# A change to a kernel

A Trainium2 kernel in raw Bass. Each change is traced through the code before it is run; then its result is given, and at the end why.

## The inputs

From the reference program:

~~~python
D_MODEL = 1024
BATCH = 1
SEQ = 512
DEPTH = 2
GRID_W = 64
CTX_LEN = 256
EPS = 1e-6
N_BRANCH = 4
BR_W = 512
CONV_K = 31
RET_HEADS = 4
RET_DIM = BR_W // RET_HEADS
MLSTM_HEADS = 4
MLSTM_DIM = BR_W // MLSTM_HEADS
MLSTM_CONV_K = 3
MLSTM_GATES = 4 * MLSTM_HEADS
ATTN_HEADS = 8
ATTN_KV_HEADS = 2
ATTN_DIM = BR_W // ATTN_HEADS
WINDOW = 128
BLOCK = 128
CHUNK = 128
ROPE_BASE = 10000.0
NEG_INIT = -1e30
PEER_HEADS = 8
PEER_KEYS = 128
PEER_EXPERTS = PEER_KEYS * PEER_KEYS
PEER_QDIM = 256
PEER_TOPK = 16
PEER_TOKENS = 128
CONV_IN = 2 * BR_W
RET_IN = 4 * BR_W
MLSTM_IN = 4 * BR_W + MLSTM_GATES
ATTN_IN = ATTN_HEADS * ATTN_DIM + 2 * ATTN_KV_HEADS * ATTN_DIM
GATE_IN = N_BRANCH * D_MODEL
IN_SPLITS = (CONV_IN, RET_IN, MLSTM_IN, ATTN_IN, GATE_IN)
P_IN = CONV_IN + RET_IN + MLSTM_IN + ATTN_IN + GATE_IN
kernel_name = "hybrid_gated_dit_peer_block"
~~~

The reference program's inputs, by name, type and shape:

~~~text
x: float32 [1, 512, 1024]
c: float32 [1, 1024]
ctx: float32 [1, 256, 1024]
c_ctx: float32 [1024]
mod_w: float32 [2, 1024, 6144]
mod_b: float32 [2, 6144]
norm1_g: float32 [2, 1024]
norm2_g: float32 [2, 1024]
w_in: float32 [2, 1024, 10000]
conv_w: float32 [2, 31, 512]
conv_b: float32 [2, 512]
conv_ln_g: float32 [2, 512]
conv_ln_b: float32 [2, 512]
ret_decay: float32 [2, 2, 4]
mlstm_conv_w: float32 [2, 3, 1024]
mlstm_conv_b: float32 [2, 1024]
mlstm_gate_b: float32 [2, 4, 4]
attn_sink: float32 [2, 8]
w_branch: float32 [2, 4, 512, 1024]
w_out: float32 [2, 1024, 1024]
peer_wq: float32 [2, 1024, 2048]
peer_keys: float32 [2, 2, 128, 128]
peer_u: float32 [2, 16384, 1024]
peer_v: float32 [2, 16384, 1024]
final_g: float32 [1024]
~~~

## The kernel

This version passes the check below. Parts that the changes do not touch are left out, as marked.

~~~python
from contextlib import ExitStack
import numpy as np
import concourse.bass as bass
from concourse import mybir
P = 128
D = 1024
KD = D // P
CTX, LAT = 256, 512
TOK = CTX + LAT
NB = TOK // P
CB = CTX // P
DEPTH = 2
GRID_W = 64
BR = 512
BB = BR // P
# ... lines 16 to 19 left out
NEG = -1e30
HEADS, TOPK, KEYS = 8, 16, 128
EXPERTS = KEYS * KEYS
SLOTS = HEADS * TOPK
NSCORE = 2 * HEADS * KEYS
P_IN = 10000
C_CONV_A, C_CONV_G = 0, 512
C_RQ, C_RK, C_RV, C_RG = 1024, 1536, 2048, 2560
C_MQ, C_MK, C_MV, C_MO, C_MG = 3072, 3584, 4096, 4608, 5120
C_AQ, C_AK = 5136, 5648
# ... lines 30 to 35 stand in the diff
URING, VRING, DRING = 8, 8, 8
F32 = mybir.dt.float32
U32 = mybir.dt.uint32
ALU = mybir.AluOpType
ACT = mybir.ActivationFunctionType
AX = mybir.AxisListType.X
SEG_CTX, SEG_LAT = (0, CTX), (CTX, LAT)
def out_segs(l):
    return [SEG_CTX, SEG_LAT] if l < DEPTH - 1 else [SEG_LAT]
def out_blocks(l):
    return list(range(NB)) if l < DEPTH - 1 else list(range(CB, NB))
ALL_SEGS = [SEG_CTX, SEG_LAT]
CONST = {}
def const_table():
    parts, at = [], 0
    def put(name, a):
# ... lines 52 to 54 left out
        parts.append(a)
# ... lines 56 to 85 left out
    return np.concatenate(parts, axis=1)
# ... lines 87 to 118 left out
class Flow:
# ... lines 120 to 127 left out
    def done(self, ins, sem, step=None, by=1):
        ins.then_inc(self.sem(sem), by)
# ... lines 130 to 133 left out
    def at(self, *step):
        sem, value = self.known[step] if self.known else ("first_building", 1)
        return self.sem(sem), value
    def mark(self, step, sem):
        self.sem(sem)
        self.marks[step] = (sem, self.count[sem])
def build(nc, ins, out, known):
    ctx = ExitStack()
    with ctx:
        fl = Flow(nc, ctx, known)
        at = fl.at
# ... lines 145 to 153 left out
        YS = take(4 * BB * TOK)
        HT = take(KD * TOK)
        WR = take(RING * KD * W)
# ... lines 157 to 168 left out
        WRr = WR.rearrange("p (r n) -> p r n", r=RING)
# ... lines 170 to 181 left out
        SIL = small(KD * 2)
# ... lines 183 to 191 left out
        def work(*sizes):
            at, got = 0, []
            for n in sizes:
                got.append(WK[:, at:at + n])
                at += n
            assert at <= WKN, (at, WKN)
            return got
# ... lines 199 to 214 left out
        def mlstm_work():
# ... lines 216 to 221 left out
            return dict(Q=blocks4(q), K=blocks4(k), V=blocks4(v_, NB), pad=blocks4(pad, 2),
                        C=[a.rearrange("p (x h e) -> p x h e", x=2, h=NH) for a in (c_, c2)],
                        N=[blocks4(a, 2) for a in (n_, n2)], cols=blocks4(cols, NB),
                        m0=m0, bc=blocks4(bc, 2), em=bc[:, 0:TOK], gw=blocks4(bc[:, TOK:TOK + KD * P], KD),
# ... lines 226 to 229 left out
        def attn_work():
            q, k, v_, raw, s_, p_, pt, y = work(BB * TOK, TOK, NB * P, 2 * LAT, 2 * 5 * P, 2 * 5 * P, 2 * 5 * P, 2 * BR)
            return dict(Q=blocks4(q), K=k, V=blocks4(v_, NB), raw=blocks4(raw, 2), S=blocks4(s_, 2), P=blocks4(p_, 2),
                        PT=blocks4(pt, 2), Y=blocks4(y, 2))
        def merge_work():
            gs, prd, _, acc, ga, tmp = work(4 * LAT, LAT, NB * D - 5 * LAT, KD * TOK, 2 * D, 2 * W)
            return blocks4(acc, KD), blocks4(gs, 4), prd, ga, tmp
        def out_work():
            y = [YS[:, x * D:(x + 1) * D] for x in range(6)]
            return WK[:, 0:NB * D].rearrange("p (b d) -> p b d", b=NB), YS[:, 0:2 * D], YS[:, 2 * D:4 * D], y[4], y[5]
        def peer_work():
            (h2, ga, hb, iu, iv, gb, dots, ac, w_, dg, inx, gnx, s_, sv, si, sif, cand, cand2, cv, ci, cu, cf, i1, i2,
             ce, cs) = work(NB * D, 2 * D, D, SLOTS, SLOTS, SLOTS, SLOTS, SLOTS, SLOTS, DRING * P, SLOTS, SLOTS,
                            NSCORE, 256, 256, 256, 256, 256, SLOTS, SLOTS, SLOTS, SLOTS, SLOTS, SLOTS, SLOTS, HEADS)
            ring = [YS[:, x * D:(x + 1) * D] for x in range(12)] + [HT[:, x * D:(x + 1) * D] for x in range(4)]
# ... lines 245 to 250 left out
                        ci=blocks4(ci.bitcast(U32), HEADS), cu=cu.bitcast(U32), cf=cf, i1=i1, i2=i2,
                        ce=blocks4(ce, HEADS), csum=cs)
        w_in = ins["w_in"]
        modr = ins["mod_rows"]
        rowsd = ins["mlstm_rows"]
        def w_view(a, k):
            return a.rearrange("(k p) n -> p k n", p=P)
        PLAN = []
        def plan(name, parts):
            PLAN.append((name, parts))
# ... lines 261 to 268 stand in the diff
                return whole(v[:, :, c0:c0 + W])
            for h in range(2):
                plan(("conv_g", l, h), cols(C_CONV_G + h * W))
                plan(("conv_a", l, h), cols(C_CONV_A + h * W))
            for tag, c0 in (("rk", C_RK), ("rv", C_RV), ("rq", C_RQ), ("rg", C_RG),
                            ("mgate", None), ("mq", C_MQ), ("mk", C_MK), ("mv", C_MV), ("mo", C_MO)):
                if tag == "mgate":
                    plan((tag, l, 0), [(lambda w: w[:, 0:KD * 16].rearrange("p (k n) -> p k n", k=KD),
                                        v[:, :, C_MG:C_MG + 16])])
                    continue
                for h in range(2):
                    plan((tag, l, h), cols(c0 + h * W))
            plan(("akv", l, 0), cols(C_AK))
            for h in range(2):
                plan(("aq", l, h), [
                    ((lambda w, b=b, g=g: w[:, 0:KD * W].rearrange("p (k n) -> p k n", k=KD)
                      [:, :, b * P + g * AD:b * P + (g + 1) * AD]),
                     v[:, :, C_AQ + (g * 4 + 2 * h + b) * AD:C_AQ + (g * 4 + 2 * h + b + 1) * AD])
                    for b in range(2) for g in range(2)])
            for j in range(D // W):
                for i in range(4):
                    plan(("gate", l, j, i), cols(C_GATE + i * D + j * W))
                    plan(("branch", l, j, i), whole(w_view(ins["w_branch"][l, i], BB)[:, :, j * W:(j + 1) * W], BB))
            for j in range(D // W):
                plan(("out", l, j), whole(w_view(ins["w_out"][l], KD)[:, :, j * W:(j + 1) * W]))
            for part in range(2):
# ... lines 295 to 300 stand in the diff
                                             "peer")]
        stage_names.append("final")
        ENG = ("tensor", "vector", "scalar", "gpsimd")
        class Engine:
            def __init__(self, eng, name):
                self.eng, self.name, self.sem, self.first = eng, name, None, True
            def stage(self, s):
                if self.sem is not None:
                    self.finish()
                n = stage_names.index(s)
# ... lines 311 to 324 left out
            def step(self, *step):
                fl.count[self.sem] += 1
                if step:
                    fl.marks[step] = (self.sem, fl.count[self.sem])
                return fl.sem(self.sem), 1
# ... lines 330 to 334 left out
            def step(self):
                self.n += 1
                return fl.sem("route_steps"), 1
# ... lines 338 to 343 left out
        def bank_of(name):
            return banks[banks_of[name]]
        @block.tensor
        def _(eng):
            pe = Engine(eng, "tensor")
            mm = nc.tensor.matmul
            def bank(name):
                g = len(order)
                order.append(name)
                banks_of[name] = g % BANKS
                if g >= BANKS:
                    eng.wait_ge(*at("read", order[g - BANKS]))
                return banks[g % BANKS]
            def weight(name, k=KD):
                n = SLOT[name]
                eng.wait_ge(*at("loaded", name))
                return WRr[:, n % RING, 0:k * W].rearrange("p (k n) -> p k n", k=k)
            def used(name):
                fl.mark(("used", name), pe.sem)
            def project(tag, l, h, segs):
                w = weight((tag, l, h))
                for m in range(2):
                    for t0, n in segs:
                        b = bank((tag, l, 2 * h + m, t0))
                        for k in range(KD):
                            i = mm(b[:, 0:n], w[:, k, m * P:(m + 1) * P], HTk[:, k, t0:t0 + n],
                                   start=(k == 0), stop=(k == KD - 1))
                        i.then_inc(*pe.step("full", (tag, l, 2 * h + m, t0)))
                used((tag, l, h))
            def project_tok(tag, l, h, c0, n):
                w = weight((tag, l, h))
                for t in range(NB):
                    b = bank((tag + "_tok", l, h, t))
                    for k in range(KD):
                        i = mm(b[:, 0:n], HTk[:, k, t * P:(t + 1) * P], w[:, k, c0:c0 + n],
                               start=(k == 0), stop=(k == KD - 1))
                    i.then_inc(*pe.step("full", (tag + "_tok", l, h, t)))
            def rotate(tag, l, ms, perm, src):
                for m in ms:
                    b = bank((tag + "_rot", l, m))
                    eng.wait_ge(*at(tag + "_raw", l, m))
                    mm(b[:, :], const(perm), src(m), start=True, stop=True).then_inc(*pe.step("full", (tag + "_rot", l, m)))
            def norm_sums(tag, l, groups, y, sq, mean):
                for what, src in (("mean", y), ("var", sq)):
                    for t0, n in out_segs(l):
                        for g, blocks in enumerate(groups):
                            b = bank((tag, what, l, g, t0))
                            eng.wait_ge(*at(tag + "_" + what, l, g, t0))
                            for j, m in enumerate(blocks):
                                i = mm(b[:, 0:n], const(mean), src(m, t0, n), start=(j == 0), stop=(j == len(blocks) - 1))
                            i.then_inc(*pe.step("full", (tag, what, l, g, t0)))
            pe.stage("mod")
# ... lines 396 to 408 stand in the diff
                for t in range(NB):
                    for half in range(2):
                        b = bank(("xT", l, t, half))
                        eng.wait_ge(*at("xn", l, t))
                        for k in range(4):
                            i = nc.tensor.transpose(b[:, k * P:(k + 1) * P],
                                                    xn[t % 2][:, (half * 4 + k) * P:(half * 4 + k + 1) * P], ident)
                        i.then_inc(*pe.step("full", ("xT", l, t, half)))
                pe.stage(("ret", l))
                R = ret_work()
                CP, Y, SG, SQ, RS = conv_work()
# ... lines 420 to 425 left out
                for h in range(2):
                    project_tok("rv", l, h, 0, W)
                    used(("rv", l, h))
# ... lines 429 to 433 left out
                for c in range(NB):
                    b = bank(("rkT", l, c))
# ... lines 436 to 439 left out
                for d, chunks in ((0, scan_order(0)), (1, scan_order(1))):
                    for c in chunks[:-1]:
                        b = bank(("rS", l, d, c))
                        eng.wait_ge(*at("rkd", l, d, c))
                        for h in range(NH):
                            i = mm(b[:, h * P:(h + 1) * P], R["kd"][:, h, :], R["V"][:, c, h * P:(h + 1) * P],
# ... lines 446 to 469 left out
                M = mlstm_work()
# ... lines 471 to 538 left out
                A = attn_work()
# ... lines 540 to 620 left out
                def transposed(t):
                    for half in range(2):
# ... lines 623 to 627 left out
                        i.then_inc(*pe.step("full", ("hT", l, t, half)))
# ... lines 629 to 661 left out
                for b0, nb, base in peer_calls(l):
                    with eng.Fori(0, nb) as i:
                        for n in range(SLOTS):
# ... lines 665 to 668 left out
                            mm(banks[6][:, :], G["diag"][:, n % DRING, :], G["v"][n % VRING][:, 0:512],
                               start=(n == 0), stop=(n == SLOTS - 1))
                            mm(banks[7][:, :], G["diag"][:, n % DRING, :], G["v"][n % VRING][:, 512:1024],
# ... lines 672 to 675 left out
        def _(eng):
# ... lines 677 to 686 left out
                        fl.mark(("read", (tag, "mean", l, g, t0)), dv.sem)
# ... lines 688 to 697 left out
            def rope(tag, l, nb, cos, sin, raw, dst, between=lambda m: None):
                for m in range(nb):
                    eng.wait_ge(*at("full", (tag + "_rot", l, m)))
                    b = bank_of((tag + "_rot", l, m))
                    v.tensor_tensor(dst(m), raw(m), const(cos), ALU.mult).then_inc(*dv.step())
                    eng.wait_ge(*dv.latest())
                    v.tensor_tensor(raw(m), b[:, :], const(sin), ALU.mult).then_inc(*dv.step("read", (tag + "_rot", l, m)))
                    eng.wait_ge(*dv.latest())
                    v.tensor_tensor(dst(m), dst(m), raw(m), ALU.add).then_inc(*dv.step(tag + "_roped", l, m))
                    eng.wait_ge(*dv.latest())
# ... lines 708 to 723 stand in the diff
                xn = work(D, D)
                eng.wait_ge(*at("layer", l))
                for s in range(2):
                    v.scalar_tensor_tensor(SC1[:, s * KD:(s + 1) * KD], SC1[:, s * KD:(s + 1) * KD], 1.0,
                                                 par("n1g"), ALU.add, ALU.mult).then_inc(*dv.step())
                    eng.wait_ge(*dv.latest())
                fl.mark(("sc1", l), dv.sem)
                v.scalar_tensor_tensor(T8[0], LG, -1.0, LG, ALU.mult, ALU.max).then_inc(*dv.step("rabs", l))
                eng.wait_ge(*dv.latest())
# ... lines 733 to 737 left out
                for t in range(NB):
                    eng.wait_ge(*at("ssq", l, t))
                    v.tensor_scalar(RSQ[:, t:t + 1], SSQ[:, t:t + 1], 1.0 / D, EPS, ALU.mult, ALU.add).then_inc(*dv.step())
# ... lines 741 to 751 left out
                    for k in range(4):
                        kk = 4 + k
                        i = v.tensor_scalar(HTk[:, kk, t * P:(t + 1) * P], b[:, k * P:(k + 1) * P],
                                            SC1[:, s * KD + kk:s * KD + kk + 1], SH1[:, s * KD + kk:s * KD + kk + 1],
                                            ALU.mult, ALU.add)
                        i.then_inc(*dv.step())
                    fl.mark(("read", ("xT", l, t, 1)), dv.sem)
                dv.stage(("ret", l))
                R = ret_work()
                CP, Y, SG, SQ, RS = conv_work()
# ... lines 762 to 772 left out
                            v.tensor_tensor(CP[:, 2 * h + m, o:o + n], b[:, 0:n], SG[:, m, t0:t0 + n], ALU.mult).then_inc(*dv.step("read", ("conv_a", l, 2 * h + m, t0)))
                            eng.wait_ge(*dv.latest())
                    fl.mark(("conv_glu", l, h), dv.sem)
                def taps(h, t0, n):
                    cw, cb = par("conv_w"), par("conv_b")
                    o = pad_at(t0) - TAPS // 2
                    for j in range(TAPS):
                        for m in (2 * h, 2 * h + 1):
                            dst = Y[:, m, t0:t0 + n]
                            src = CP[:, m, o + j:o + j + n]
                            tap = cw[:, m * TAPS + j:m * TAPS + j + 1]
                            if j == 0:
                                v.tensor_scalar(dst, src, tap, cb[:, m:m + 1], ALU.mult, ALU.add).then_inc(*dv.step())
                            else:
                                eng.wait_ge(*dv.latest(1))
                                v.scalar_tensor_tensor(dst, src, tap, dst, ALU.mult, ALU.add).then_inc(*dv.step())
# ... lines 789 to 792 left out
                for h in range(NH):
# ... lines 794 to 798 left out
                    v.tensor_tensor(R["dec"][:, h, :], R["dec"][:, h, :], R["dtmp"][:, h, :], ALU.add).then_inc(*dv.step())
# ... lines 800 to 823 left out
                    v.tensor_copy(YSb[:, BB:2 * BB, c * P:(c + 1) * P], blocks4(b[:, :])).then_inc(*dv.step("read", ("ro", l, c)))
                    eng.wait_ge(*dv.latest())
                prev = None
                for d in range(2):
                    chunks = scan_order(d)
                    for n_, c in enumerate(chunks[:-1]):
                        if prev:
                            eng.wait_ge(*at("full", prev))
                        v.tensor_tensor(R["kd"], R["kt"][:, c, :].rearrange("p (h j) -> p h j", h=NH),
                                              KDEC[:, d * 4:d * 4 + 4].unsqueeze(2).to_broadcast([P, NH, P]), ALU.mult).then_inc(*dv.step("rkd", l, d, c))
# ... lines 834 to 839 left out
                            v.tensor_copy(new.rearrange("p h e -> p (h e)"), b[:, :]).then_inc(*dv.step("read", prev))
                            eng.wait_ge(*dv.latest())
                        else:
# ... lines 843 to 846 left out
                            v.tensor_tensor(new.rearrange("p h e -> p (h e)"), new.rearrange("p h e -> p (h e)"),
                                                 b[:, :], ALU.add).then_inc(*dv.step("read", prev))
# ... lines 849 to 876 left out
                M = mlstm_work()
                v.memset(M["gw"], 0.0).then_inc(*dv.step())
                eng.wait_ge(*dv.latest())
                eng.wait_ge(*at("loaded", ("mgate", l, 0)))
                src = WRr[:, SLOT[("mgate", l, 0)] % RING, 0:KD * 16].rearrange("p (k n) -> p k n", k=KD)
                for qd, kind in enumerate((0, 2, 1, 3)):
                    v.tensor_copy(M["gw"][:, :, 32 * qd:32 * qd + 4], src[:, :, 4 * kind:4 * kind + 4]).then_inc(*dv.step())
                fl.mark(("gw", l), dv.sem)
                fl.mark(("used", ("mgate", l, 0)), dv.sem)
                eng.wait_ge(*at("gate_bias", l))
                I, F_, B, A_, MM, MT, WP, EM, T = (M[x] for x in ("i", "f", "b", "a", "m", "mt", "wp", "em", "t"))
                for t0, n in ALL_SEGS:
                    eng.wait_ge(*at("full", ("mgate", l, t0)))
                    b = bank_of(("mgate", l, t0))
                    v.tensor_scalar(I[0:64, t0:t0 + n], b[0:64, 0:n], GB[0:64, 0:1], None, ALU.add).then_inc(*dv.step())
                    eng.wait_ge(*dv.latest())
                    v.tensor_scalar(F_[0:64, t0:t0 + n], b[64:128, 0:n], GB[64:128, 1:2], None, ALU.add).then_inc(*dv.step("read", ("mgate", l, t0)))
# ... lines 894 to 901 left out
                for d in range(2):
                    q = slice(32 * d, 32 * d + 32)
                    for c in range(NB):
                        s = chunk_slice(d, c)
                        v.tensor_tensor_scan(B[q, s], const("ones")[q, :], F_[q, s], 0.0, ALU.mult, ALU.add).then_inc(*dv.step())
# ... lines 907 to 912 left out
                for d in range(2):
                    q = slice(32 * d, 32 * d + 32)
                    for n_, c in enumerate(scan_order(d)):
# ... lines 916 to 920 left out
                        if n_ < NB - 1:
                            v.tensor_tensor(m0[q, n_ + 1:n_ + 2], MM[q, e:e + 1], B[q, e:e + 1], ALU.add).then_inc(*dv.step())
# ... lines 923 to 927 left out
                v.tensor_tensor(MT[0:64, :], B[0:64, :], MM[0:64, :], ALU.add).then_inc(*dv.step("mrowlogs", l))
# ... lines 929 to 932 left out
                for x, (tag, m) in enumerate(order_qk):
                    cw, cb = par("mconv_w"), par("mconv_b")
                    ch = m + (BB if tag == "mk" else 0)
                    for t0, n in (out_segs(l) if tag == "mq" else ALL_SEGS):
                        o = mpad_at(t0) - 1
                        pad = M["pad"][:, x % 2, :]
                        dst = M["Q" if tag == "mq" else "K"][:, m, t0:t0 + n]
                        eng.wait_ge(*at("mpad", l, tag, m, t0))
                        v.tensor_scalar(dst, pad[:, o:o + n], cw[:, 3 * ch:3 * ch + 1], cb[:, ch:ch + 1],
                                              ALU.mult, ALU.add).then_inc(*dv.step())
                        eng.wait_ge(*dv.latest())
                        for j in (1, 2):
                            v.scalar_tensor_tensor(dst, pad[:, o + j:o + j + n], cw[:, 3 * ch + j:3 * ch + j + 1],
                                                         dst, ALU.mult, ALU.add).then_inc(*dv.step())
# ... lines 947 to 964 left out
                for n_ in range(NB):
# ... lines 966 to 994 left out
                    for d, c in turn:
                        if n_ < NB - 1:
# ... lines 997 to 1001 left out
                                v.tensor_copy(flat(new), b[:, :]).then_inc(*dv.step("read", ("mC", l, d, c)))
                                eng.wait_ge(*at("full", ("mn", l, d, c)))
                                b = bank_of(("mn", l, d, c))
                                v.tensor_copy(nn, b[:, 0:4]).then_inc(*dv.step("read", ("mn", l, d, c)))
                            else:
# ... lines 1007 to 1009 left out
                                v.tensor_tensor(new, old, dec.to_broadcast([P, NH, P]), ALU.mult).then_inc(*dv.step())
# ... lines 1011 to 1014 left out
                                v.tensor_tensor(flat(new), flat(new), b[:, :], ALU.add).then_inc(*dv.step("read", ("mC", l, d, c)))
                                eng.wait_ge(*at("full", ("mn", l, d, c)))
                                b = bank_of(("mn", l, d, c))
                                v.tensor_tensor(nn, nn, b[:, 0:4], ALU.add).then_inc(*dv.step("read", ("mn", l, d, c)))
                    for d, c in turn:
                        bc, den = M["bc"][:, d, :], M["den"][d]
                        if c in out_blocks(l):
# ... lines 1022 to 1025 left out
                            v.tensor_tensor(den, b[:, :], den, ALU.max).then_inc(*dv.step("read", ("mden", l, d, c)))
# ... lines 1027 to 1033 left out
                                v.tensor_tensor(y, h4(b[:, :]), h4(den), ALU.mult).then_inc(*dv.step("read", ("mnum", l, d, c)))
                            else:
                                v.tensor_tensor(den, b[:, :], den, ALU.mult).then_inc(*dv.step("read", ("mnum", l, d, c)))
                                eng.wait_ge(*dv.latest())
                                v.tensor_tensor(y, y, h4(den), ALU.add).then_inc(*dv.step())
# ... lines 1039 to 1052 left out
                A = attn_work()
# ... lines 1054 to 1078 left out
                        fl.mark(("read", ("aloc", l, t, h)), dv.sem)
# ... lines 1080 to 1094 left out
                def divided(t, h):
                    eng.wait_ge(*at("aexp", l, t, h))
                    v.tensor_tensor(DN[:, h:h + 1], SUM[:, h:h + 1], SE[:, h:h + 1], ALU.add).then_inc(*dv.step())
# ... lines 1098 to 1117 left out
                for j in range(D // W):
                    for i_ in range(4):
                        for m in range(2):
                            for t0, n in out_segs(l):
# ... lines 1122 to 1127 left out
                                    v.tensor_tensor(acc, b[:, 0:n], g, ALU.mult).then_inc(*dv.step("read", ("branch", l, j, i_, m, t0)))
                                    eng.wait_ge(*dv.latest())
                                else:
                                    v.tensor_tensor(PRD[:, 0:n], b[:, 0:n], g, ALU.mult).then_inc(*dv.step("read", ("branch", l, j, i_, m, t0)))
                                    eng.wait_ge(*dv.latest())
                                    v.tensor_tensor(acc, acc, PRD[:, 0:n], ALU.add).then_inc(*dv.step())
# ... lines 1134 to 1140 left out
                    v.tensor_copy(HTk[:, 4:8, t * P:(t + 1) * P], b[:, :].rearrange("p (k i) -> p k i", k=4)).then_inc(*dv.step("read", ("hT", l, t, 1)))
                eng.wait_ge(*at("ga1", l))
                for t in out_blocks(l):
                    s = 0 if t >= CB else 1
                    for j in range(D // W):
# ... lines 1146 to 1148 left out
                        v.tensor_tensor(tmp, b[:, 0:W], GA[:, s * D + j * W:s * D + (j + 1) * W], ALU.mult).then_inc(*dv.step("read", ("out", l, j, t)))
                        eng.wait_ge(*dv.latest())
                        x = Xb[:, t, j * W:(j + 1) * W]
                        v.tensor_tensor(x, x, tmp, ALU.add).then_inc(*dv.step("added", l, j, t))
                    if t == out_blocks(l)[0]:
                        eng.wait_ge(*at("mod2", l))
                        for s_ in range(2):
                            sc = SC2[:, s_ * D:(s_ + 1) * D]
                            v.scalar_tensor_tensor(sc, sc, 1.0, G2, ALU.add, ALU.mult).then_inc(*dv.step())
                    eng.wait_ge(*at("ssq2", l, t))
                    v.tensor_scalar(RSQ[:, t:t + 1], SSQ[:, t:t + 1], 1.0 / D, EPS, ALU.mult, ALU.add).then_inc(*dv.step())
# ... lines 1160 to 1166 left out
                    v.tensor_tensor(H2[:, t, :], H2[:, t, :], SH2[:, s * D:(s + 1) * D], ALU.add).then_inc(*dv.step("h2", l, t))
# ... lines 1168 to 1176 left out
                    v.tensor_copy(YSb[:, 2 * h + 1, t0:t0 + n], b[:, 0:n]).then_inc(*dv.step("read", ("wq0", l, 2 * h + 1, t0)))
# ... lines 1178 to 1196 left out
                def candidates(r, h):
# ... lines 1198 to 1200 left out
                    v.tensor_tensor(CAND.rearrange("p (a b) -> p a b", a=TOPK), a, b_, ALU.add).then_inc(*r.step())
# ... lines 1202 to 1221 left out
                def pick_keys(r, x):
# ... lines 1223 to 1236 left out
                    v.tensor_reduce(G["i1" if x == 0 else "i2"], OH, AX, ALU.add).then_inc(*r.step())
                    eng.wait_ge(*r.latest())
                def experts(r):
                    v.scalar_tensor_tensor(G["i2"], G["i1"], float(KEYS), G["i2"], ALU.mult, ALU.add).then_inc(*r.step())
                    eng.wait_ge(*r.latest())
                    v.tensor_scalar(G["idx"], G["i2"], float(l * EXPERTS), None, ALU.add).then_inc(*r.step())
                    eng.wait_ge(*r.latest())
                def gates(r, nth):
                    eng.wait_ge(fl.sem("scores_exp"), nth + 1)
                    v.tensor_reduce(G["csum"], G["ce"], AX, ALU.add).then_inc(*r.step())
# ... lines 1247 to 1249 left out
                    v.tensor_tensor(G["gate"].rearrange("p (h k) -> p h k", h=HEADS), G["ce"],
                                    G["csum"].unsqueeze(2).to_broadcast([P, HEADS, TOPK]), ALU.mult).then_inc(*r.step())
# ... lines 1252 to 1269 left out
                for b0, nb, base in peer_calls(l):
                    s = 0 if b0 >= CB else 1
                    with eng.Fori(0, nb) as i:
# ... lines 1273 to 1319 left out
                        v.tensor_tensor(X[:, bass.ds(i * D + b0 * D, 512)], X[:, bass.ds(i * D + b0 * D, 512)],
                                        banks[6][:, :], ALU.add).then_inc(fl.sem("half_added"), 1)
                        eng.wait_ge(fl.sem("indices_staged"), routed(l, it + 1) + 1)
                        eng.wait_ge(fl.sem("half_added"), it + 1)
                        v.tensor_tensor(X[:, bass.ds(i * D + (b0 * D + 512), 512)], X[:, bass.ds(i * D + (b0 * D + 512), 512)],
                                        banks[7][:, :], ALU.add).then_inc(fl.sem("residual_added"), 1)
# ... lines 1326 to 1329 left out
            for t in range(CB, NB):
                eng.wait_ge(*at("ssq2", DEPTH, t))
                v.tensor_scalar(RSQ[:, t:t + 1], SSQ[:, t:t + 1], 1.0 / D, EPS, ALU.mult, ALU.add).then_inc(*dv.step())
                eng.wait_ge(*dv.latest())
                v.reciprocal(RSQ[:, t:t + 1], RSQ[:, t:t + 1]).then_inc(*dv.step("rsq2", DEPTH, t))
                eng.wait_ge(*dv.latest())
                eng.wait_ge(*at("rs2", DEPTH, t))
# ... lines 1337 to 1340 left out
        def _(eng):
            sc = Engine(eng, "scalar")
            act = nc.scalar.activation
            def norm_side(tag, l, groups, y, sq, rs):
# ... lines 1345 to 1350 left out
                for t0, n in out_segs(l):
                    for g, blocks in enumerate(groups):
                        eng.wait_ge(*at("full", (tag, "var", l, g, t0)))
                        b = bank_of((tag, "var", l, g, t0))
                        act(rs(g, t0, n), b[:, 0:n], ACT.Sqrt, bias=EPSC).then_inc(*sc.step(tag + "_root", l, g, t0))
                        fl.mark(("read", (tag, "var", l, g, t0)), sc.sem)
# ... lines 1357 to 1360 left out
            act(SIL, SIL, ACT.Silu).then_inc(*sc.step("silu_c"))
            eng.wait_ge(*sc.latest())
            for l in range(DEPTH):
# ... lines 1364 to 1368 left out
                act(T8[2], T8[1], ACT.Ln, bias=1.0).then_inc(*sc.step("rln", l))
# ... lines 1370 to 1378 left out
                for t in range(NB):
# ... lines 1380 to 1386 left out
                    for k in range(4):
                        act(HTk[:, k, t * P:(t + 1) * P], b[:, k * P:(k + 1) * P], ACT.Identity,
                                  bias=SH1[:, s * KD + k:s * KD + k + 1], scale=SC1[:, s * KD + k:s * KD + k + 1]).then_inc(*sc.step())
                    fl.mark(("read", ("xT", l, t, 0)), sc.sem)
                sc.stage(("ret", l))
                R = ret_work()
                CP, Y, SG, SQ, RS = conv_work()
# ... lines 1394 to 1403 left out
                            fl.mark(("read", ("conv_g", l, 2 * h + m, t0)), sc.sem)
# ... lines 1405 to 1410 left out
                for tag, scale, dst in (("rk", float(P) ** -0.5, "K"), ("rq", 1.0, "Q")):
                    for m in range(BB):
                        for t0, n in (ALL_SEGS if tag == "rk" else out_segs(l)):
                            eng.wait_ge(*at("full", (tag, l, m, t0)))
                            b = bank_of((tag, l, m, t0))
                            if t0 == 0:
                                act(R[dst][:, m, 0:n], b[:, 0:n], ACT.Copy, scale=scale).then_inc(*sc.step("read", (tag, l, m, t0)))
# ... lines 1418 to 1423 left out
                                fl.mark(("read", (tag, l, m, t0)), sc.sem)
# ... lines 1425 to 1440 left out
                        fl.mark(("read", ("rg", l, m, t0)), sc.sem)
                sc.stage(("mlstm", l))
                M = mlstm_work()
# ... lines 1444 to 1447 left out
                act(T[0:64, :], T[0:64, :], ACT.Ln, bias=1.0).then_inc(*sc.step("mln", l))
# ... lines 1449 to 1465 left out
                        fl.mark(("read", (tag, l, m, t0)), sc.sem)
                for tag, m in order_qk:
                    for t0, n in (out_segs(l) if tag == "mq" else ALL_SEGS):
                        eng.wait_ge(*at("mconv", l, tag, m, t0))
                        dst = M["Q" if tag == "mq" else "K"][:, m, t0:t0 + n]
                        act(dst, dst, ACT.Silu).then_inc(*sc.step())
# ... lines 1472 to 1486 left out
                        fl.mark(("read", ("mo", l, m, t0)), sc.sem)
                sc.stage(("attn", l))
                A = attn_work()
                for tag, nbk in (("ak", 1), ("aq", BB)):
                    for m in range(nbk):
                        for t0, n in (ALL_SEGS if tag == "ak" else out_segs(l)):
                            eng.wait_ge(*at("full", (tag, l, m, t0)))
                            b = bank_of((tag, l, m, t0))
                            if t0 == 0:
                                dst = A["K"][:, 0:n] if tag == "ak" else A["Q"][:, m, 0:n]
                                act(dst, b[:, 0:n], ACT.Copy).then_inc(*sc.step("read", (tag, l, m, t0)))
# ... lines 1498 to 1503 left out
                                fl.mark(("read", (tag, l, m, t0)), sc.sem)
                seq_th = [(t, h) for t in out_blocks(l) for h in range(AH)]
                MX, NM, SE, DN, RC, SUM = AW
                for x in range(len(seq_th) + 2):
                    if x < len(seq_th):
# ... lines 1509 to 1515 left out
                        act(SE[:, h:h + 1], SINK[:, h:h + 1], ACT.Exp, bias=NM[:, h:h + 1]).then_inc(*sc.step("aexp", l, t, h))
# ... lines 1517 to 1525 left out
                            fl.mark(("read", ("apl", l, t, h)), sc.sem)
# ... lines 1527 to 1545 left out
                                fl.mark(("read", ("gate", l, j, i_, m, t0)), sc.sem)
# ... lines 1547 to 1569 left out
                        fl.mark(("read", ("score", l, t, g)), sc.sem)
# ... lines 1571 to 1613 left out
            SQX = YS[:, 0:D]
            for t in range(CB, NB):
                act(SQX, Xb[:, t, :], ACT.Square, accum_out=SSQ[:, t:t + 1]).then_inc(*sc.step("ssq2", DEPTH, t))
                eng.wait_ge(*sc.latest())
            for t in range(CB, NB):
                eng.wait_ge(*at("rsq2", DEPTH, t))
                act(RSB[:, t:t + 1], RSQ[:, t:t + 1], ACT.Sqrt).then_inc(*sc.step("rs2", DEPTH, t))
                eng.wait_ge(*sc.latest())
            sc.finish()
        @block.gpsimd
        def _(eng):
            po = Engine(eng, "gpsimd")
            po.stage("mod")
            for name in ("dots_done", "v_summed", "residual_added"):
# ... lines 1628 to 1642 stand in the diff
                po.stage(("norm", l))
                po.stage(("ret", l))
                if l:
                    dma(ins["parked"].rearrange("b p d -> p b d"), Xb[:, CB:NB, :], "x_parked", ("x_parked", l))
                po.stage(("mlstm", l))
                M = mlstm_work()
                if l == 0:
                    eng.wait_ge(*at("gb_zero"))
                for x, (kind, p0) in enumerate(((0, 0), (2, 32))):
                    dma(GB[p0:p0 + 4, 0:1], ins["mlstm_gate_b"][l, kind].rearrange("(h o) -> h o", o=1), "gate_bias_loaded")
                    dma(GB[64 + p0:64 + p0 + 4, 1:2], ins["mlstm_gate_b"][l, kind + 1].rearrange("(h o) -> h o", o=1),
# ... lines 1654 to 1656 left out
                for d in range(2):
                    for kind, rows in enumerate((M["m"], M["wp"], M["em"])):
                        dma(rowsd[d, :, kind].rearrange("c (h i) -> h c i", h=NH),
                            rows[32 * d:32 * d + 4, :].rearrange("h (c i) -> h c i", c=NB), "rows_stored")
                fl.mark(("rows_stored", l), "rows_stored")
                eng.wait_ge(*at("rows_stored", l))
                for n_ in range(NB):
                    for d in range(2):
# ... lines 1665 to 1669 left out
                        dma(M["bc"][:, d, :], rowsd[d:d + 1, c].rearrange("o k n -> o (k n)").partition_broadcast(P)
# ... lines 1671 to 1678 left out
                utab = ins["peer_u"]
                vtab = ins["peer_v"]
# ... lines 1681 to 1711 left out
        def _(eng):
            def dma(dst, src, sem, step=None, slow=False):
                fl.done(eng.dma_start(dst, src, allow_slow_non_contiguous=slow), sem, step, by=16)
            dma(CT, ins["consts"], "params_loaded")
            dma(Xb[:, 0:CB, :], ins["ctx"][0].rearrange("(b p) d -> p b d", p=P), "params_loaded")
            dma(Xb[:, CB:NB, :], ins["x"][0].rearrange("(b p) d -> p b d", p=P), "params_loaded")
            dma(SIL, ins["cvec"], "params_loaded")
            fl.mark(("params",), "params_loaded")
            def layer_vectors(l):
# ... lines 1721 to 1723 left out
                eng.wait_ge(*at("mod_stored", l))
                if l == 0:
                    eng.wait_ge(*at("mod_stored", 0))
                dma(PR, ins["params"][l], "layer_loaded")
                dma(LG, ins["ret_decay"][l].rearrange("(o d) h -> o (d h)", o=1).to_broadcast([P, 8]), "layer_loaded")
                dma(SINK, ins["attn_sink"][l:l + 1, :].to_broadcast([P, AH]), "layer_loaded")
                dma(KEYT, ins["keysT"][l], "layer_loaded")
                for s in range(2):
                    for dst, part in ((SH1, 0), (SC1, 1)):
                        dma(dst[:, s * KD:(s + 1) * KD], modr[l, s, part * D:(part + 1) * D].rearrange("(k p) -> p k", p=P),
# ... lines 1734 to 1746 stand in the diff
                        eng.wait_ge(*at("end", e, ("attn", l)))
                    GA = merge_work()[3]
                    for s in range(2):
                        dma(GA[:, s * D:(s + 1) * D], modr[l, s:s + 1, 2 * D:3 * D].to_broadcast([P, D]), "ga1_loaded")
                    if l == 0:
                        dma(Xb[:, 0:CB, :], ins["ctx"][0].rearrange("(b p) d -> p b d", p=P), "ga1_loaded")
                        dma(Xb[:, CB:NB, :], ins["x"][0].rearrange("(b p) d -> p b d", p=P), "ga1_loaded")
                    else:
                        dma(Xb[:, CB:NB, :], ins["parked"].rearrange("b p d -> p b d"), "ga1_loaded")
                    fl.mark(("ga1", l), "ga1_loaded")
                if name == ("out", l, D // W - 1):
# ... lines 1758 to 1760 left out
                    for s in range(2):
                        dma(SC2[:, s * D:(s + 1) * D], modr[l, s:s + 1, 4 * D:5 * D].to_broadcast([P, D]), "mod2_loaded")
                        dma(SH2[:, s * D:(s + 1) * D], modr[l, s:s + 1, 3 * D:4 * D].to_broadcast([P, D]), "mod2_loaded")
                    dma(G2, ins["norm2_g"][l:l + 1, :].to_broadcast([P, D]), "mod2_loaded")
                    fl.mark(("mod2", l), "mod2_loaded")
                if name == ("wq1", l, HEADS * 256 // W - 1):
# ... lines 1767 to 1769 left out
                    for s in range(2):
                        dma(G["ga"][:, s * D:(s + 1) * D], modr[l, s:s + 1, 5 * D:6 * D].to_broadcast([P, D]), "ga2_loaded")
                    fl.mark(("ga2", l), "ga2_loaded")
                    if l + 1 < DEPTH:
# ... lines 1774 to 1776 left out
            for e in ENG:
                eng.wait_ge(*at("end", e, ("peer", DEPTH - 1)))
            dma(work(D)[0], ins["final_g"].rearrange("(o d) -> o d", o=1).to_broadcast([P, D]), "final_g_loaded", ("final_g",))
            for t in range(CB, NB):
                eng.wait_ge(*at("result", t))
                dma(out[0, (t - CB) * P:(t - CB + 1) * P, :], Xb[:, t, :], "result_stored")
# ... lines 1783 to 1787 left out
def program(nc, ins, out, known):
    scratch = {"parked": nc.dram_tensor("parked", (NB - CB, P, D), F32).ap(),
               "mod_rows": nc.dram_tensor("mod_rows", (DEPTH, 2, 6 * D), F32).ap(),
               "mlstm_rows": nc.dram_tensor("mlstm_rows", (2, NB, 3, BR), F32).ap()}
# ... lines 1792 to 1809 left out
def kernel(**inputs):
# ... lines 1811 to 1814 left out
    for _ in range(2):
        nc = bacc.Bacc("TRN2", target_bir_lowering=False, num_devices=1)
        ins = {k: nc.dram_tensor(f"in_{k}", a.shape, F32, kind="ExternalInput").ap() for k, a in arrays.items()}
# ... lines 1818 to 1821 left out
~~~

## The check

Each version is built for the chip and then run in the instruction-level simulator with its race detector on. The run must end, and the outputs must be finite and agree with the reference within bounds. A version can fail by a data race, a semaphore race, a deadlock, NaN or inf, wrong values, a read of memory that it has not written, or a refusal by the build. The simulator fills memory that was never written with NaN and refuses most reads of bytes that still belong to an earlier tile.

## Change 1, to the kernel above

~~~diff
--- before.py
+++ after.py
@@ -30,6 +30,10 @@
 C_GATE = 5904
 W = 256
 RING = 4
+COLS = 4
+MOD_RING = 4
+MOD_K = KD // 2
+MOD_GROUPS = 6 * D // W // COLS
 CPAD = TOK + 4 * (TAPS // 2)
 MPAD = TOK + 4
 BANKS = 8
@@ -261,8 +265,10 @@
         def whole(src, k=KD):
             return [(lambda w: w[:, 0:k * W].rearrange("p (k n) -> p k n", k=k), src)]
         for l in range(DEPTH):
-            for c in range(6 * D // W):
-                plan(("mod", l, c), whole(w_view(ins["mod_w"][l], KD)[:, :, c * W:(c + 1) * W]))
+            for g in range(MOD_GROUPS):
+                for half in range(KD // MOD_K):
+                    plan(("mod", l, g, half), [(lambda w: w, w_view(ins["mod_w"][l], KD)
+                                                [:, half * MOD_K:(half + 1) * MOD_K, g * COLS * W:(g + 1) * COLS * W])])
         for l in range(DEPTH):
             v = w_view(w_in[l], KD)
             def cols(c0):
@@ -295,6 +301,14 @@
                 for j in range(HEADS * 256 // W):
                     plan((f"wq{part}", l, j), whole(w_view(ins["peer_wq"][l], KD)[:, :, j * W:(j + 1) * W]))
         SLOT = {name: n for n, (name, _) in enumerate(PLAN)}
+        MODS = DEPTH * MOD_GROUPS * KD // MOD_K
+        def mod_slot(n):
+            n, size = n % MOD_RING, MOD_K * COLS * W
+            a = WR if n < MOD_RING // 2 else YS
+            n %= MOD_RING // 2
+            return a[:, n * size:(n + 1) * size].rearrange("p (k n) -> p k n", k=MOD_K)
+        def mod_rows(a, j, l):
+            return a[32 * j:32 * j + 2, l * MOD_GROUPS * W:(l + 1) * MOD_GROUPS * W].rearrange("p (g n) -> p g n", g=MOD_GROUPS)
         stage_names = ["mod"]
         for l in range(DEPTH):
             stage_names += [(s, l) for s in ("norm", "ret", "mlstm", "attn", "merge", "out", "peerq", "route",
@@ -396,13 +410,19 @@
             eng.wait_ge(*at("params"))
             eng.wait_ge(*at("silu_c"))
             for l in range(DEPTH):
-                for c in range(6 * D // W):
-                    w = weight(("mod", l, c))
-                    b = bank(("mod", l, c))
-                    for k in range(KD):
-                        i = mm(b[0:2, 0:W], SIL[:, 2 * k:2 * k + 2], w[:, k, :], start=(k == 0), stop=(k == KD - 1))
-                    i.then_inc(*pe.step("full", ("mod", l, c)))
-                    used(("mod", l, c))
+                for g in range(MOD_GROUPS):
+                    b = bank(("mod", l, g))
+                    for half in range(KD // MOD_K):
+                        name = ("mod", l, g, half)
+                        eng.wait_ge(*at("loaded", name))
+                        w = mod_slot(SLOT[name])
+                        for k in range(half * MOD_K, (half + 1) * MOD_K):
+                            for j in range(COLS):
+                                i = mm(b[32 * j:32 * j + 2, 0:W], SIL[:, 2 * k:2 * k + 2], w[:, k % MOD_K, j * W:(j + 1) * W],
+                                       start=(k == 0), stop=(k == KD - 1), tile_position=(0, 32 * j))
+                        i.then_inc(*pe.step())
+                        used(name)
+                    fl.mark(("full", ("mod", l, g)), pe.sem)
             for l in range(DEPTH):
                 pe.stage(("norm", l))
                 xn = work(D, D)
@@ -708,16 +728,16 @@
                     between(m)
                 fl.mark((tag + "_ready", l), dv.sem)
             dv.stage("mod")
-            MR, MB = work(6 * D, 6 * D)
+            MR, MB = work(DEPTH * MOD_GROUPS * W, DEPTH * MOD_GROUPS * W)
             eng.wait_ge(*at("params"))
+            eng.wait_ge(*at("mod_b"))
             for l in range(DEPTH):
-                eng.wait_ge(*at("mod_b", l))
-                if l:
-                    eng.wait_ge(*at("mod_stored", l - 1))
-                for c in range(6 * D // W):
-                    eng.wait_ge(*at("full", ("mod", l, c)))
-                    b = bank_of(("mod", l, c))
-                    v.tensor_tensor(MR[0:2, c * W:(c + 1) * W], b[0:2, 0:W], MB[0:2, c * W:(c + 1) * W], ALU.add).then_inc(*dv.step("read", ("mod", l, c)))
+                for g in range(MOD_GROUPS):
+                    eng.wait_ge(*at("full", ("mod", l, g)))
+                    b = bank_of(("mod", l, g))
+                    for j in range(COLS):
+                        v.tensor_tensor(mod_rows(MR, j, l)[:, g, :], b[32 * j:32 * j + 2, 0:W], mod_rows(MB, j, l)[:, g, :],
+                                        ALU.add).then_inc(*dv.step("read", ("mod", l, g)))
                 fl.mark(("mod_rows", l), dv.sem)
             for l in range(DEPTH):
                 dv.stage(("norm", l))
@@ -1628,15 +1648,18 @@
                 eng.sem_inc(fl.sem(name), 1)
             fl.done(nc.gpsimd.memset(AW_EPS, EPS), "eps_set", ("eps",))
             fl.done(nc.gpsimd.memset(GB, 0.0), "gb_zero", ("gb_zero",))
-            MR, MB = work(6 * D, 6 * D)
+            MR, MB = work(DEPTH * MOD_GROUPS * W, DEPTH * MOD_GROUPS * W)
             def dma(dst, src, sem, step=None):
                 fl.done(eng.dma_start(dst, src), sem, step, by=16)
             for l in range(DEPTH):
-                if l:
-                    eng.wait_ge(*at("mod_rows", l - 1))
-                dma(MB[0:2, :], ins["mod_b"][l:l + 1, :].to_broadcast([2, 6 * D]), "mod_bias_loaded", ("mod_b", l))
+                bias = ins["mod_b"][l:l + 1, :].to_broadcast([2, 6 * D]).rearrange("s (g j n) -> j s g n", g=MOD_GROUPS, j=COLS)
+                for j in range(COLS):
+                    dma(mod_rows(MB, j, l), bias[j], "mod_bias_loaded", ("mod_b",))
+            for l in range(DEPTH):
                 eng.wait_ge(*at("mod_rows", l))
-                dma(modr[l], MR[0:2, :], "mod_rows_stored", ("mod_stored", l))
+                rows = modr[l].rearrange("s (g j n) -> j s g n", g=MOD_GROUPS, j=COLS)
+                for j in range(COLS):
+                    dma(rows[j], mod_rows(MR, j, l), f"mod_rows_stored{l}", ("mod_stored", l))
             eng.wait_ge(*at("mod_stored", DEPTH - 1))
             eng.sem_inc(*po.step())
             for l in range(DEPTH):
@@ -1734,13 +1757,19 @@
                             "layer_loaded", slow=True)
                 fl.mark(("layer", l), "layer_loaded")
             for n, (name, parts) in enumerate(PLAN):
-                if n >= RING:
-                    eng.wait_ge(*at("used", PLAN[n - RING][0]))
-                for dst, src in parts:
-                    dma(dst(WRr[:, n % RING, :]), src, f"weights_loaded{n % RING}")
-                fl.mark(("loaded", name), f"weights_loaded{n % RING}")
+                if n < MODS:
+                    if n >= MOD_RING:
+                        eng.wait_ge(*at("used", PLAN[n - MOD_RING][0]))
+                    for dst, src in parts:
+                        dma(dst(mod_slot(n)), src, f"weights_loaded{n % MOD_RING}")
+                    fl.mark(("loaded", name), f"weights_loaded{n % MOD_RING}")
+                else:
+                    eng.wait_ge(*at("used", PLAN[max(n - RING, MODS - 1)][0]))
+                    for dst, src in parts:
+                        dma(dst(WRr[:, n % RING, :]), src, f"weights_loaded{n % RING}")
+                    fl.mark(("loaded", name), f"weights_loaded{n % RING}")
                 l = name[1]
-                if name[0] == "mod" and l == DEPTH - 1 and name[2] == 6 * D // W - 1:
+                if name[0] == "mod" and n == MODS - 1:
                     layer_vectors(0)
                 if name == ("branch", l, 0, 3):
                     for e in ENG:
~~~

### Trace

1. The hunks, in order.
 - Constants: COLS = 4, MOD_RING = 4, MOD_K = 4, MOD_GROUPS = 6*1024//256//4 = 6.
 - PLAN: the 48 "mod" entries become 2*6*2 = 24, each [128, 4, 1024].
 - Helpers: MODS, `mod_slot` (WR and YS), `mod_rows` (rows 32j and 32j+1).
 - TensorE: four column tiles per bank, one bank per group.
 - VectorE: MR and MB change size; four adds per group; one wait on `mod_b`.
 - GpSimd: 8 bias DMAs on `mod_bias_loaded`, 4 stores per layer on `mod_rows_stored{l}`.
 - Sync: separate ring handling for n < MODS.

2. Slots. MODS = 2*6*8//4 = 24, equal to the PLAN entries. `size` = 4*4*256 = 4096 floats. WR holds RING*KD*W = 8192, so slots 0 and 1 are [0:4096] and [4096:8192]. YS holds 4*4*768 = 12288, so slots 2 and 3 fit in [0:8192]. For n = 3, a = YS and n becomes 1, giving [4096:8192]. For n = 23, 23 % 4 = 3, the same region. Source and slot are both [128, 4, 1024]. The lambda captures no loop variable, and `src` is evaluated at once. Shapes agree.

3. Is a slot refilled while TensorE reads it? n = 4 waits on used PLAN[0]; n = 23 waits on used PLAN[19]. `used(name)` marks the count just raised by the last matmul of the half (k = 3 or 7, j = 3). The Trainium skill's TensorE page says matmuls complete in program order, so one increment covers all 16. Closed.

4. Handover to the old ring. n = 24 waits on PLAN[max(20, 23)] = PLAN[23], as do 25, 26 and 27; n = 28 waits on PLAN[24]. Ring slot 0, WR[0:2048], lies inside mod slot 0, and use 23 follows every earlier mod use. Readers use `WRr[:, n % RING]` with the same SLOT, so 24 maps to 0 on both sides; the mgate copy on VectorE uses the same expression.

5. Can mixed increments meet a wait on `weights_loaded0`? n = 0, 4, ..., 20 and then 24 use it. Load 4 is issued only after used 0, hence after TensorE passed the wait for load 0. Load 24 comes after used 23, which implies the wait on load 20 was passed. Each semaphore has one mod load in flight. Closed by the two `used` waits.

6. YS as weight storage: does another writer or live datum sit there? Printed uses are YSb in the ret stage and later, the out and peer work, and SQX at the end. The startup DMAs fill CT, Xb and SIL. Is Xb an alias of YS? `SQX = YS[:, 0:D]` is written while Xb is read, and the ga1 reload fills Xb around branch work, so they are separate. The first stage in which YSb appears is ret, after norm, whose HT and transposes TensorE starts only after all mod matmuls. The wait inside `Engine.stage` is left out and is not guessed at. VectorE has itself waited on full ("mod", 1, 5) before norm, which covers every mod matmul that reads YS. ScalarE is taken in step 11.

7. TensorE arithmetic. For group 0 half 0, k runs 0..3 and j 0..3: out b[32j:32j+2, 0:256], stationary SIL[:, 2k:2k+2], moving w[:, k, 256j:256j+256]. Half 1 has k = 4..7 with k % 4 = 0..3 from the second slot. start is true only at k = 0 and stop only at k = 7. The output column is g*1024 + 256j + n, as in the source slice.
 Four accumulation groups are open in one bank. Does the start for j = 1 wipe j = 0? The PSUM page makes the zero region bank × the quadrants written; M = 2 at 32j touches one quadrant. Groups in different quadrants are independent. Row tile 0 is common, and different column tiles may write one bank. Position (0, 96) matches the output partition and is among the allowed starts. K = 128 starts at partition 0. Legal.

8. Marks and banks. `fl.mark(("full", ("mod", l, g)), pe.sem)` follows the second half's step, so it names the increment on k = 7, j = 3. `bank` at order index 8 waits on the read of ("mod", 0, 2)'s bank partner, order[0] = ("mod", 0, 0). That read mark is set four times by VectorE; the last, j = 3, stands, and VectorE completes in order. A bank is reused only after all four reads. Order shrinks from 48 to 12 mod names, so later names move by 36 % 8 = 4 banks. `banks_of` follows. The peer loop names banks[6] and banks[7] outright: could a displaced reader still hold those? Its diag matmuls depend on routing, which follows the score reads; the loop's waits at 665 to 668 are left out. Nothing printed ties those banks to a particular earlier name.

9. VectorE adds. MR is WK[:, 0:3072] and MB WK[:, 3072:6144], less than the former 12288 in total. The add reads one PSUM operand and one SBUF operand, both at partition 32j, [2, 256], and writes MR at 32j. One PSUM input only, fp32. MB bytes: bias DMAs fill rows 32j and 32j+1, columns l*1536 to l*1536+1536, all before the wait. `("mod_b",)` is marked eight times, the last at 128, and equals the key of `at("mod_b")`. A wait for the full total of one semaphore leaves no ambiguity.

10. Stores. Bias and `modr[l]` use "s (g j n) -> j s g n"; row j is [2, 6, 256], as `mod_rows(MR, j, l)`. Default n is 256, and column g*1024 + 256j + n agrees with step 7. Store 0 waits on ("mod_rows", 0), VectorE's count after 24 adds. The layer 1 adds write columns 1536:3072 and do not touch what store 0 reads, and the layer 1 bias has its own columns of MB (step 9), so for these bytes the removed `mod_stored` and `mod_rows` waits are not missed. With one semaphore per layer, the wait for 64 on layer 0 cannot be met by layer 1 increments.

11. GpSimd now ends the stage on `mod_stored` 1 alone. May store 0 still read MR[:, 0:1536] when norm writes xn = WK[:, 0:2048]? VectorE waits on `at("layer", 0)` before anything in norm. That mark is behind sync's `eng.wait_ge(*at("mod_stored", l))` with l = 0, so store 0 has landed. ScalarE's Ln on T8 needs data from VectorE's "rabs", which comes after the same layer wait and after every mod matmul; its square pass is printed later, so it inherits both orders. The exact lines 1364 to 1368 are left out, but T8[1] cannot be formed sooner. Store 1 is covered by GpSimd's wait and the stage end.

12. Deadlock? Sync issues loads up to 23, needing used 19 at most, then enters `layer_vectors(0)`, which waits on mod_stored 0: it needs groups 0 to 5 (loads 0 to 11), the bias and GpSimd's stores. None needs sync again. TensorE's layer 1 banks wait only on VectorE reads, which wait on the bias and fulls. Load 24 waits on used 23. No cycle. DRAM reads of modr[1] stand behind `at("mod_stored", 1)`.

13. Forecast: a pass. The riskiest new access is the layer 0 store's read of MR against the norm's xn write, closed by the `layer` wait behind sync's `mod_stored` 0 wait. Next is interleaved accumulation in one bank, closed by the per-quadrant zero region. Remaining doubt lies in the unseen stage barrier and the shifted banks at the peer loop.

Verdict before the run: it passes the check (chance of passing: 85 in 100).

### Result

The version passed the check. It also gave the right result on a Trainium2 chip.

## Why change 1 passed

A near version failed with a semaphore race:

~~~text
SemaphoreRace: Pool (I-22982) increments semaphore 232:mod_rows_stored from 64 to 80 and is not ordered after SP (I-27760)'s wait for it >= 64, which can be met by Pool (I-22977) (incremented it to 16), Pool (I-22978) (incremented it to 32), Pool (I-22979) (incremented it to 48), Pool (I-22980) (incremented it to 64) and also by Pool (I-22978) (incremented it to 32), Pool (I-22979) (incremented it to 48), Pool (I-22980) (incremented it to 64) and this update: on hardware the wait may pass after either.
~~~

From that version to this one (the hunks that bear on the fault; 5 others are left out):

~~~diff
--- before.py
+++ after.py
@@ -1656,5 +1660,5 @@
                 rows = modr[l].rearrange("s (g j n) -> j s g n", g=MOD_GROUPS, j=COLS)
                 for j in range(COLS):
-                    dma(rows[j], mod_rows(MR, j, l), "mod_rows_stored", ("mod_stored", l))
+                    dma(rows[j], mod_rows(MR, j, l), f"mod_rows_stored{l}", ("mod_stored", l))
             eng.wait_ge(*at("mod_stored", DEPTH - 1))
             eng.sem_inc(*po.step())
~~~

The easiest place to break is the pair of four-DMA stores that GpSimd makes from MR. The near version put both layers on `"mod_rows_stored"`. Layer 0 brings it to 4*16 = 64, and the layer 1 stores carry it on to 128.

The change removed VectorE's `eng.wait_ge(*at("mod_stored", l - 1))`. A layer 1 store can therefore start while layer 0's are still landing.

SP's wait for >= 64 could then be met by three layer 0 increments plus one from layer 1. The message says so: Pool I-22982 raises the count from 64 to 80, unordered after SP I-27760's wait, and it can stand in for I-22977. That I-22982 is the first layer 1 store is likely, from its count.

In this version `f"mod_rows_stored{l}"` gives each layer its own semaphore. Then 64 means exactly the four stores of layer 0, which `layer_vectors(0)` needs before it reads `modr[0]`.

The rule is in the message, and the Trainium skill's DMA page warns of the same thing for DMAs in flight that share one semaphore.

The old kernel also shared the semaphore, with one store per layer. There the removed VectorE wait delayed the layer 1 rows until store 0 had landed in full, so its increment could not help meet the first wait.

The trace in hindsight. The forecast was right. Step 10 decided it: "the wait for 64 on layer 0 cannot be met by layer 1 increments". Step 13 nevertheless named the reuse of MR by xn as the riskiest access, not this wait.

Step 8 is false in "waits on the read of ("mod", 0, 2)'s bank partner, order[0]". Order index 8 is ("mod", 1, 2); ("mod", 0, 2) is index 2, in bank 2. The awaited name, order[0] = ("mod", 0, 0), is right.

Step 11 is false in "its square pass is printed later": the norm's square pass stands in left-out lines, and the printed `ACT.Square` belongs to the final stage.

Steps 6, 8 and 11 leaned on left-out lines. The simulator pass settles the stage barrier and the shifted banks for the checker. The correct chip result shows no harm in that run.

To carry over. When a change splits one DMA into several per layer on a shared semaphore and removes the wait that kept the layers apart, check whether the next layer's increments can help meet the earlier layer's wait.
